# A change to a kernel

A Trainium2 kernel in raw Bass. Each change is traced through the code before it is run; then its result is given, and at the end why.

## The inputs

From the reference program:

~~~python
D_MODEL = 2048
BATCH = 1
SEQ = 512
DEPTH = 1
MLA_V_DIM = 128
MLA_HEADS = (D_MODEL // 2) // MLA_V_DIM
MLA_NOPE_DIM = 128
MLA_ROPE_DIM = 64
MLA_QK_DIM = MLA_NOPE_DIM + MLA_ROPE_DIM
Q_LORA_RANK = 512
KV_LORA_RANK = 512
ROPE_THETA = 10000.0
SWA_HEAD_DIM = 64
SWA_HEADS = (D_MODEL // 2) // SWA_HEAD_DIM
SWA_KV_HEADS = 2
SWA_GROUP = SWA_HEADS // SWA_KV_HEADS
WINDOW = 128
NUM_BUCKETS = 32
MAX_DISTANCE = 128
Q_BLOCK = 128
MIX_WIDTH = MLA_HEADS * MLA_V_DIM + SWA_HEADS * SWA_HEAD_DIM
D_FF = ((-(-8 * D_MODEL // 3)) + 255) // 256 * 256
IN_SIZES = (Q_LORA_RANK, KV_LORA_RANK, MLA_ROPE_DIM,
            SWA_HEADS * SWA_HEAD_DIM, SWA_KV_HEADS * SWA_HEAD_DIM, SWA_KV_HEADS * SWA_HEAD_DIM)
IN_WIDTH = sum(IN_SIZES)
RMS_EPS = 1e-6
NEG_INF = -1e30
kernel_name = "hymba_mla_swa_sink_t5_sandwich"
_drawn_inputs = setup_inputs
def setup_inputs(seed: int = 0) -> dict:
    key = jax.random.key(seed)
    ks = jax.random.split(key, 20)
    f32 = jnp.float32
    def w(k, shape, fan_in):
        return jax.random.normal(k, shape, f32) * fan_in ** -0.5
    def gain(k, shape):
        return 1.0 + 0.05 * jax.random.normal(k, shape, f32)
    x = jax.random.normal(ks[0], (BATCH, SEQ, D_MODEL), f32)
    positions = jnp.broadcast_to(jnp.arange(SEQ, dtype=jnp.int32)[None, :], (BATCH, SEQ))
    return {
        "x": x,
        "positions": positions,
        "g_mix_pre": gain(ks[1], (DEPTH, D_MODEL)),
        "w_in": w(ks[2], (DEPTH, D_MODEL, IN_WIDTH), D_MODEL),
        "g_cq": gain(ks[3], (DEPTH, Q_LORA_RANK)),
        "g_ckv": gain(ks[4], (DEPTH, KV_LORA_RANK)),
        "w_uq": w(ks[5], (DEPTH, Q_LORA_RANK, MLA_HEADS * MLA_QK_DIM), Q_LORA_RANK),
        "w_ukv": w(ks[6], (DEPTH, KV_LORA_RANK, MLA_HEADS * (MLA_NOPE_DIM + MLA_V_DIM)), KV_LORA_RANK),
        "sinks": 0.5 * jax.random.normal(ks[7], (DEPTH, SWA_HEADS), f32),
        "rel_bias": 0.5 * jax.random.normal(ks[8], (NUM_BUCKETS, SWA_HEADS), f32),
        "w_o": w(ks[9], (DEPTH, MIX_WIDTH, D_MODEL), MIX_WIDTH),
        "g_mix_post": gain(ks[10], (DEPTH, D_MODEL)),
        "g_ffn_pre": gain(ks[11], (DEPTH, D_MODEL)),
        "w_gate": w(ks[12], (DEPTH, D_MODEL, D_FF), D_MODEL),
        "w_up": w(ks[13], (DEPTH, D_MODEL, D_FF), D_MODEL),
        "w_down": w(ks[14], (DEPTH, D_FF, D_MODEL), D_FF),
        "g_ffn_post": gain(ks[15], (DEPTH, D_MODEL)),
    }
def setup_inputs(seed=0):
    import zlib
    import numpy as np
    out = dict(_drawn_inputs(seed))
    spreads = {}
    factors = {'sinks': 8.0}
    for name, (base, spread) in spreads.items():
        noise = np.random.default_rng([zlib.crc32(name.encode()), seed]).standard_normal(out[name].shape)
        drawn = base * np.exp(spread * noise) if base else spread * noise
        out[name] = __import__('jax').numpy.asarray(drawn.astype(out[name].dtype))
    for name, factor in factors.items():
        out[name] = (out[name] * factor).astype(out[name].dtype)
    return out
~~~

## The kernel

This version passes the check below. Parts that the changes do not touch are left out, as marked.

~~~python
import math
from contextlib import ExitStack
import numpy as np
import concourse.bass as bass
from concourse import mybir
F32 = mybir.dt.float32
F32R = mybir.dt.float32r
I32 = mybir.dt.int32
ALU = mybir.AluOpType
ACT = mybir.ActivationFunctionType
AX = mybir.AxisListType
P = 128
D = 2048
S = 512
DFF = 5632
# ... lines 16 to 42 left out
Q_FFN = Q_OUT + 16
FF_TILES = DFF // P
FF_PAIRS = FF_TILES // 2
Q_END = Q_FFN + 2 * FF_TILES
# ... lines 47 to 78 left out
def build(nc, x, positions, g_mix_pre, w_in, g_cq, g_ckv, w_uq, w_ukv, sinks, rel_bias, w_o,
          g_mix_post, g_ffn_pre, w_gate, w_up, w_down, g_ffn_post, buckets, inv_freq, out):
    ctx = ExitStack()
    with ctx:
# ... lines 83 to 171 left out
        w_b11 = sb("w_b11", 48, [P, 4, 512])
        w_b12 = sb("w_b12", 56, [P, 4, 512])
        w_b22 = sb("w_b22", 64, [P, 4, 512])
        w_b21 = sb("w_b21", 118, [P, 4, 512])
        w_t2 = sb("w_t2", 126, [P, 4, 512])
# ... lines 177 to 225 left out
        b11_in, b12_in, b22_in, b21_in = (sem(n) for n in ("b11_in", "b12_in", "b22_in", "b21_in"))
        h_in = [sem(f"h_in{f}") for f in range(7)]
        g_row_in = sem("g_row_in")
        d_sum = sem("d_sum")
        d_hi = sem("d_hi")
        d_lo = sem("d_lo")
# ... lines 232 to 277 left out
        used = sem("used")
# ... lines 279 to 330 left out
        def split_hi(q, slot):
            nc.scalar.wait_ge(raw_in[slot], (q - slot) * 8 + 16)
            if not isinstance(q, int) or q >= 2:
                nc.scalar.wait_ge(used, q - 1)
# ... lines 335 to 337 left out
        def split_lo(q, slot):
            nc.vector.wait_ge(hi_ready, q + 1)
            for hi, src, dst in split_parts(q, slot):
                last = nc.vector.tensor_tensor(dst, src, f(hi), ALU.subtract)
# ... lines 342 to 369 left out
        CHUNKS = (2, 4, 4, 4, 4, 4)
        FIRST_PAIR = [sum(CHUNKS[:c]) for c in range(len(CHUNKS) + 1)]
        ITERS = 2 * len(CHUNKS)
        PRODUCTS = 7 * ITERS
        SUM_OF = {1: 0, 2: 1, 3: 2, 6: 3}
        def product(n):
            it, f_ = divmod(n, 7)
            return it, f_, it // 2, it % 2, CHUNKS[it // 2]
        def weights_form(f_, np_):
            return (w_b11, w_b12, w_t2, w_b11, w_b22, w_b21, w_t2)[f_][:, 0:np_, :]
# ... lines 380 to 403 left out
        @block.sync
        def _(sp_):
            def fetch(q, src, view):
                if q >= 2:
                    sp_.wait_ge(lo_ready, q - 1)
                sp_.dma_start(view, src).then_inc(raw_in[q % 2], 16)
            for q, (_, _, c) in enumerate(IN_PANELS):
                fetch(q, win_v[:, :, c:c + P], k16(raw[q % 2]))
                if q == 0:
                    for n in range(4):
                        cols_n = slice(512 * n, 512 * n + 512)
                        sp_.dma_start(xin[:, :, cols_n], x_cols[:, :, cols_n]).then_inc(x_in[n], 16)
            for p in range(PAIRS):
                q = Q_MLA + 2 * p
                fetch(q, wuq_v[:, :, 384 * p:384 * p + 384], k4(raw[q % 2], 384))
                fetch(q + 1, wukv_v[:, :, 512 * p:512 * p + 512], k4(raw[(q + 1) % 2]))
            for i in range(16):
                q = Q_OUT + i
                cb, kg = i // 4, KG_ORDER[i % 4]
                fetch(q, wo_v[:, 4 * kg:4 * kg + 4, 512 * cb:512 * cb + 512], k4(raw[q % 2]))
                if i == 3:
                    sp_.wait_ge(act_l, N_MIX)
                    for t in range(TB):
                        sp_.dma_start(x1[:, t, :], x_v[t]).then_inc(x_again, 16)
            def fetch_w(c, cb, half_k, half_n, dst, done):
                j0 = FIRST_PAIR[c] + half_k * FF_PAIRS
                n0 = half_n * 1024 + cb * 512
                sp_.dma_start(dst[:, 0:CHUNKS[c], :], wd_v[:, j0:j0 + CHUNKS[c], n0:n0 + 512]).then_inc(done, 16)
            def fetch_h(c, f_):
                j0, np_ = FIRST_PAIR[c], CHUNKS[c]
                sp_.wait_ge(h_out, 16 * (j0 + np_))
                if f_ < 6:
                    sp_.dma_start(f(hfs[f_][0][:, 0:np_, :, :]).rearrange("p j h n -> p j (h n)"),
                                  h_forms[f_, :, j0:j0 + np_, :]).then_inc(h_in[f_], 16)
                else:
                    for part in range(np_ // 2):
                        sp_.dma_start(f(hfs[6][part][:, :, :, :]).rearrange("p j h n -> p j (h n)"),
                                      h_forms[6, :, j0 + 2 * part:j0 + 2 * part + 2, :]).then_inc(h_in[6], 16)
            for j in range(2 * FF_TILES):
                q = Q_FFN + j
                sp_.wait_ge(lo_ready, q - 1)
                tile_ = (j // 4) + FF_PAIRS * (j // 2 % 2)
                src = (wg_v, wu_v)[j % 2][:, :, P * tile_:P * tile_ + P]
                sp_.dma_start(k16(raw[q % 2]), src).then_inc(raw_in[q % 2], 16)
                if j >= 8 and j % 4 == 2:
                    pair_no = j // 4 - 1
                    sp_.wait_ge(h_lo, 3 * (pair_no + 1))
                    sp_.dma_start(h_forms[:, :, pair_no, :].rearrange("f p n -> p f n"),
                                  f(hst[:, :, :, :]).rearrange("p f h n -> p f (h n)")).then_inc(h_out, 16)
                if j == 6:
                    sp_.wait_ge(h_lo, 3)
                    sp_.dma_start(h_forms[:, :, 0, :].rearrange("f p n -> p f n"),
                                  f(hst[:, :, :, :]).rearrange("p f h n -> p f (h n)")).then_inc(h_out, 16)
                    sp_.wait_ge(x1_ready, 2 * TB)
                    sp_.wait_ge(x1_pool, 2 * TB)
                    sp_.wait_ge(sumsq_x, 2 * TB)
                    for t in range(TB):
                        sp_.dma_start(x1_dram[t], x1[:, t, :]).then_inc(x1_out, 16)
                if j == 40:
                    fetch_w(0, 0, 0, 0, w_b11, b11_in)
                    fetch_w(0, 0, 0, 1, w_b12, b12_in)
                if j == 44:
                    fetch_w(0, 0, 1, 1, w_b22, b22_in)
                if j == 48:
                    fetch_h(0, 0)
                    fetch_h(0, 1)
                    fetch_h(0, 2)
            sp_.wait_ge(used, Q_END)
            fetch_h(0, 3)
            fetch_w(0, 0, 1, 0, w_b21, b21_in)
            fetch_h(0, 4)
            fetch_h(0, 5)
            sp_.wait_ge(h_lo, 3 * FF_PAIRS)
            sp_.dma_start(h_forms[:, :, FF_PAIRS - 1, :].rearrange("f p n -> p f n"),
                          f(hst[:, :, :, :]).rearrange("p f h n -> p f (h n)")).then_inc(h_out, 16)
            sp_.wait_ge(h_out, 16 * FF_PAIRS)
            fetch_h(0, 6)
            for n in range(PRODUCTS + 3):
                it, f_ = divmod(n, 7)
                if it + 1 < ITERS:
# ... lines 484 to 489 stand in the diff
                            fetch_w(c, cb, 0, 0, w_b11, b11_in)
                        elif f_ == 4:
                            fetch_w(c, cb, 1, 1, w_b22, b22_in)
                        else:
                            fetch_w(c, cb, 1, 0, w_b21, b21_in)
                elif it + 1 == ITERS and f_ in (1, 3, 4, 5):
                    sp_.wait_ge(d_lo, n + 1)
                    t = (1, 3, 4, 5).index(f_)
                    sp_.dma_start(x1_row[t][:, :], x1_dram[t]).then_inc(x1_in[t], 16)
                elif it + 1 == ITERS and f_ == 2:
                    sp_.wait_ge(d_done, PRODUCTS - 6)
                    sp_.dma_start(g_row[:, :], g_ffn_post.broadcast_to([P, D])).then_inc(g_row_in, 16)
                done = n - 3
                if done >= 0 and done // 7 % 2 and done // 14 + 1 < len(CHUNKS):
                    sp_.wait_ge(d_done, done + 1)
                    fetch_h(done // 14 + 1, done % 7)
            for t in range(TB):
                sp_.wait_ge(y_ready, t + 1)
                w = shared(t).stop
                sp_.dma_start(out_v[t][:, 0:1024], x1_row[t][:, 0:1024]).then_inc(y_out, 16)
                if w < 1024:
                    sp_.dma_start(out_v[t][:, 1024 + w:D], x1_row[t][:, 1024 + w:D]).then_inc(y_out, 16)
                sp_.wait_ge(y_pool, t + 1)
                sp_.dma_start(out_v[t][:, 1024:1024 + w], x1_row[t][:, 1024:1024 + w]).then_inc(y_out, 16)
            sp_.wait_ge(y_out, 16 * (2 * TB + 1))
        @block.gpsimd
        def _(pool):
            n = [0]
            def make(ins):
                n[0] += 1
                ins.then_inc(made, 1)
            make(nc.gpsimd.memset(ident[:, :], 0.0))
            make(nc.gpsimd.memset(rot[:, :], 0.0))
            make(nc.gpsimd.memset(ones[:, :], 1.0))
            pool.wait_ge(made, 3)
            make(nc.gpsimd.memset(relaug[NUM_BUCKETS:NUM_BUCKETS + 1, :], 1.0))
            pool.wait_ge(made, 4)
            make(nc.gpsimd.affine_select(out=ident[:, :], in_=ident[:, :], compare_op=ALU.not_equal, fill=1.0,
                                         base=0, pattern=[[-1, P]], channel_multiplier=1))
            rv = rot[:, :].rearrange("p (b h r) -> p b h r", b=2, h=2)
            make(nc.gpsimd.affine_select(out=rv[:, :, 0, :], in_=rv[:, :, 0, :], compare_op=ALU.not_equal,
                                         fill=-1.0, base=-32, pattern=[[-64, 2], [-1, 32]], channel_multiplier=1))
            pool.wait_ge(made, 6)
            make(nc.gpsimd.affine_select(out=rv[:, :, 1, :], in_=rv[:, :, 1, :], compare_op=ALU.not_equal,
                                         fill=1.0, base=0, pattern=[[-64, 2], [-1, 32]], channel_multiplier=1))
            for t in (*kpad, vpad[0]):
                make(nc.gpsimd.memset(f(t[:]), 0.0))
            for latent in range(2):
                for j in range(1, KL):
                    pool.wait_ge(squares, KL * latent + j + 1)
                    if j > 1:
                        pool.wait_ge(sq_added, (KL - 1) * latent + j - 1)
                    nc.gpsimd.tensor_tensor(sq_sum[:, :], sq_sum[:, :], sqt[:, :], ALU.add).then_inc(sq_added, 1)
            pool.wait_ge(sumsq_c, 2)
            make(nc.gpsimd.memset(f(vpad[1][:]), 0.0))
            for u in range(UNITS):
                lo = unit(u)[3]
                pool.wait_ge(s_reci, u + 1)
                blk = sp[u % 4][:, :, lo:256]
                nc.gpsimd.tensor_tensor(blk, blk, stat(u, RECI).unsqueeze(2).broadcast_to([P, 4, 256 - lo]),
                                        ALU.mult).then_inc(s_norm, 1)
            pool.wait_ge(s_out, UNITS)
            pool.wait_ge(used, N_IN)
            nc.gpsimd.memset(tri[:, :], 0.0).then_inc(made_m, 1)
            pool.wait_ge(made_m, 1)
            nc.gpsimd.affine_select(out=tri[:, 384:512], in_=tri[:, 384:512], compare_op=ALU.is_ge, fill=NEG,
                                    base=0, pattern=[[-1, P]], channel_multiplier=1).then_inc(made_m, 1)
            for t in mp:
                nc.gpsimd.memset(t[:, 2, 384:512], 0.0).then_inc(made_m, 1)
            pool.wait_ge(hi_ready, Q_FFN + 1)
            pool.wait_ge(lo_ready, Q_FFN)
            hi, src, low = split_parts(Q_FFN, Q_FFN % 2)[0]
            nc.gpsimd.tensor_tensor(low, src, f(hi), ALU.subtract).then_inc(lo_ready, 1)
            pool.wait_ge(x_again, 16 * TB)
            for t in range(TB):
# ... lines 565 to 570 stand in the diff
            for it in (ITERS - 2, ITERS - 1):
                cb = it % 2
                before = 5 * (it - ITERS + 2)
                pool.wait_ge(*evictions(7 * it))
                add_into(5, 0, cb)
                pool.wait_ge(*evictions(7 * it + 2))
                add_into(2, 0, cb)
                pool.wait_ge(y_based, before + 2)
                add_into(1, 2, cb)
                pool.wait_ge(y_based, before + 3)
                add_into(4, 1, cb)
                add_into(6, 2, cb)
            for t in range(TB):
                pool.wait_ge(y_scaled, t + 1)
                pool.wait_ge(x1_in[t], 16)
                a = x1_row[t][:, 1024:2048][:, shared(t)]
                nc.gpsimd.tensor_tensor(a, a, y_part(t, 1)[:, shared(t)], ALU.add).then_inc(y_pool, 1)
        @block.scalar
        def _(act):
            def copy_hi(dst, src, scale=None):
                if scale is None:
                    nc.scalar.activation(dst, src, ACT.Copy).then_inc(act_h, 1)
                else:
                    nc.scalar.activation(dst, src, ACT.Copy, scale=scale).then_inc(act_h, 1)
            def token_squares(src, junk):
                for t in range(TB):
                    if sumsqs[0]:
                        act.wait_ge(sumsq_x, sumsqs[0])
                    nc.scalar.activation(junk[:, :], src[:, t, :], ACT.Square,
                                         accum_out=ssum[:, t:t + 1]).then_inc(sumsq_x, 1)
                    sumsqs[0] += 1
            sumsqs = [0]
            def norm_root(t, norms_before):
                for n, (t0, t1) in enumerate(NORM_GROUPS):
                    if t1 == t + 1:
                        act.wait_ge(mean_done, norms_before + n + 1)
                        nc.scalar.activation(root[:, t0:t1], mean[:, t0:t1], ACT.Sqrt).then_inc(root_done, 1)
            act.dma_start(gpre_rows[:, :], g_mix_pre[0].rearrange("(c p) -> c p", p=P)).then_inc(gpre_in, 16)
            at_row = 0
            for src in (g_ffn_pre, g_ckv, g_cq):
                rows = src[0].rearrange("(c p) -> c p", p=P)
                act.dma_start(gain_rows[at_row:at_row + rows.shape[0], :], rows).then_inc(rows_in, 16)
                at_row += rows.shape[0]
            act.dma_start(relaug[0:NUM_BUCKETS, :], rel_bias).then_inc(bias_src_in, 16)
            act.dma_start(bsel[:, :], buckets).then_inc(bias_src_in, 16)
            act.dma_start(invf, inv_freq).then_inc(cols_in, 16)
            act.dma_start(sink, sinks.broadcast_to([P, SWA_HEADS])).then_inc(cols_in, 16)
            act.wait_ge(made, 3)
            nc.scalar.activation(ss4[:, 0, 0:1], ones[:, 0:1], ACT.Copy)
            split_hi(0, 0)
            act.wait_ge(gain_cols, 1)
            for c in range(KD):
                if c == 12:
                    split_hi(1, 1)
                act.wait_ge(tr, c + 1)
                copy_hi(act_hi0[:, c, :], chunk_bank(c), gpre[:, c:c + 1])
            for n in range(4):
                act.wait_ge(x_in[n], 16)
            token_squares(xin, junk0)
            act.wait_ge(mean_done, 1)
            nc.scalar.activation(root[:, :], mean[:, :], ACT.Sqrt).then_inc(root_done, 1)
            split_hi(2, 0)
            act.wait_ge(brow_ready, 1)
            act.dma_start(bias_row, brow[:, :]).then_inc(row_out, 16)
            act.wait_ge(row_out, 16)
            act.dma_start(bias_all, bias_row.rearrange("h w -> (h w)").unsqueeze(0)
                          .broadcast_to([P, 16 * BIAS_W])).then_inc(rows_out, 16)
            act.dma_start(pos_i[:, :], positions.broadcast_to([P, S])).then_inc(pos_in, 16)
            def split_queries_hi(gh, half):
                nc.scalar.activation(qs[gh % 2][0][:, half, :], sq[:, 2 * gh + half, :],
                                     ACT.Copy).then_inc(q_hi, 1)
            def load_band(gh):
                act.dma_start(bias_t[gh % 2][:, :, :],
                              bass.AP(tensor=bias_all.tensor, offset=4 * gh * BIAS_W + 127,
                                      ap=[[16 * BIAS_W - 1, P], [BIAS_W, 4], [1, 256]])
                              ).then_inc(band_in[gh % 2], 16)
            def window(s):
                if s >= 5:
                    u = s - 5
                    gh, _, n, _ = unit(u)
# ... lines 651 to 675 left out
            for q in range(N_IN):
# ... lines 677 to 683 left out
                elif q:
# ... lines 685 to 719 left out
            act.wait_ge(used, N_IN)
# ... lines 721 to 749 left out
            def queries_hi(p, hh):
# ... lines 751 to 754 left out
                else:
                    copy_from(used, Q_MLA + 2 * p + 1, qn[0][:, 1, :], bank[2])
# ... lines 757 to 761 left out
            for p in range(PAIRS):
# ... lines 763 to 775 left out
                copy_from(used, q + 2, vn[0][:, 2:4, :], bank[7].rearrange("p (t n) -> p t n", t=2))
# ... lines 777 to 792 left out
            for i in range(16):
                q = Q_OUT + i
                if i % 4 == 3:
                    for t in range(TB):
                        if t < TB - 1:
                            act.wait_ge(o_bank, 3 * (i // 4) + t + 1)
                        else:
                            act.wait_ge(used, q + 1)
# ... lines 801 to 825 left out
            def form_hi(n):
                it, f_, c, cb, np_ = product(n)
                if n == 0:
                    act.wait_ge(x1_out, 16 * TB)
                elif n == 1:
                    act.wait_ge(lo_ready, Q_END)
                elif n == 2:
                    act.wait_ge(used, Q_END)
                elif n >= 4:
                    act.wait_ge(d_done, n - 3)
                if f_ in SUM_OF:
                    act.wait_ge(d_sum, 4 * it + SUM_OF[f_] + 1)
                elif f_ == 0:
                    act.wait_ge(b11_in, 16 * (it + 1))
                elif f_ == 4:
                    act.wait_ge(b22_in, 16 * (it + 1))
                else:
                    act.wait_ge(b21_in, 16 * (it + 1))
                nc.scalar.activation(ring_hi[n % 4][:, 0:np_, :], weights_form(f_, np_), ACT.Copy).then_inc(d_hi, 1)
            for j in range(2 * FF_TILES):
# ... lines 846 to 849 left out
                if j == 2 * FF_TILES - 1:
# ... lines 851 to 860 left out
                if j and q + 2 < Q_END:
                    split_hi(q + 2, q % 2)
                if j == 2 * FF_TILES - 3:
                    form_hi(0)
                    form_hi(1)
            def product_copy(n):
                _, f_, _, cb, _ = product(n)
# ... lines 868 to 880 left out
            for n in range(3, PRODUCTS + 3):
                if n < PRODUCTS:
# ... lines 883 to 886 left out
                if PRODUCTS - 14 <= m < PRODUCTS - 1 and m % 7 >= 4:
                    it, cb = m // 7, m // 7 % 2
                    if m % 7 == 4:
                        act.wait_ge(y_mixed, 2 * (it - ITERS + 3))
# ... lines 891 to 903 left out
            act.wait_ge(*evictions(PRODUCTS - 1))
# ... lines 905 to 910 left out
            act.wait_ge(d_added, evictions(PRODUCTS - 1)[1] + 1)
# ... lines 912 to 918 left out
        def _(dve):
# ... lines 920 to 924 left out
            def sub_lo(dst, src, hi):
                lows[0] += 1
                dve.wait_ge(act_h, lows[0])
                nc.vector.tensor_tensor(dst, src, f(hi), ALU.subtract).then_inc(act_l, 1)
            def scaled_lo(dst, src, g, hi):
                lows[0] += 1
                dve.wait_ge(act_h, lows[0])
                nc.vector.scalar_tensor_tensor(out=dst, in0=src, scalar=g, in1=f(hi), op0=ALU.mult,
                                               op1=ALU.subtract).then_inc(act_l, 1)
# ... lines 934 to 969 left out
            def turns():
# ... lines 971 to 974 left out
                link(nc.vector.tensor_scalar(kk[:, :], kk[:, :], MAGIC, None, ALU.subtract))
                link(nc.vector.tensor_scalar(kh[:, :], kk[:, :], 1.0 / 2048, MAGIC, ALU.mult, ALU.add))
                link(nc.vector.tensor_scalar(kh[:, :], kh[:, :], MAGIC, None, ALU.subtract))
# ... lines 978 to 999 left out
            def split_queries_lo(gh, half):
                dve.wait_ge(q_hi, 2 * gh + half + 1)
                nc.vector.tensor_tensor(qs[gh % 2][1][:, half, :], sq[:, 2 * gh + half, :],
                                        f(qs[gh % 2][0][:, half, :]), ALU.subtract).then_inc(q_lo, 1)
            def window(s):
# ... lines 1005 to 1034 left out
                if s >= 3:
                    u = s - 3
                    for kb, h in halves(u):
                        dve.wait_ge(s_hi, h + 1)
                        nc.vector.tensor_tensor(spt[u % 2][1][:, kb, :], half_bank(h),
                                                f(spt[u % 2][0][:, kb, :]), ALU.subtract).then_inc(s_lo, 1)
                if 4 < s < 12 and s % 4 >= 2:
                    split_queries_lo(s // 4 + 1, s % 4 - 2)
            for q in range(N_IN):
# ... lines 1044 to 1051 left out
                dve.wait_ge(used, q + 1)
                if what in ("ckv", "cq"):
                    take(craw[q // KL][:, j, :]).then_inc(taken, 1)
                elif what == "kr":
                    take(kraw[0:64, :], slice(0, 64))
                    take(kraw[64:128, :], slice(0, 64)).then_inc(taken, 1)
                elif what == "sk":
# ... lines 1059 to 1062 left out
                elif what == "sv":
# ... lines 1064 to 1124 left out
            def transposed_lo(h):
                for i, (o, w) in enumerate(PT_PARTS):
                    dve.wait_ge(m_hi, 3 * h + i + 1)
                    nc.vector.tensor_tensor(mpt[h % 2][1][:, o:o + w], bank[4 + i][:, 0:w],
                                            f(mpt[h % 2][0][:, o:o + w]), ALU.subtract).then_inc(m_lo, 1)
# ... lines 1130 to 1162 left out
                transposed_lo(2 * p + 1)
                if p < PAIRS - 1:
                    queries_lo(0)
                    queries_lo(1)
                else:
                    mix_lo(3)
            def group_rstd(t0, t1, n_squares, n_root, n_rstd, meanwhile):
                c = slice(t0, t1)
                dve.wait_ge(o_sq, n_squares)
                link(nc.vector.tensor_reduce(ssum[:, c], ss4[:, c, :], AX.X, ALU.add))
                nc.vector.tensor_scalar(mean[:, c], ssum[:, c], 1.0 / D, EPS, ALU.mult,
                                        ALU.add).then_inc(mean_done, 1)
                for t in range(t0, t1):
                    meanwhile(t)
                dve.wait_ge(root_done, n_root)
                inverse_root(mean[:, c], root[:, c], y0[:, c], yy[:, c], cc_[:, c],
                             rstd[:, c]).then_inc(rstd_ready, 1)
                dve.wait_ge(rstd_ready, n_rstd)
            mix_lo(0)
            mix_lo(1)
            for i in range(16):
                q = Q_OUT + i
                if i == 3:
                    dve.wait_ge(gpost_in, 16)
                    dve.wait_ge(x_again, 16 * TB)
                if i % 4 == 3:
                    cb = i // 4
                    for t in range(TB):
                        def take(t):
                            nc.vector.tensor_tensor(mixn[:, t, 512 * cb:512 * cb + 512], bank[4 * (cb % 2) + t],
                                                    gpost[:, 512 * cb:512 * cb + 512], ALU.mult
                                                    ).then_inc(o_taken, 1)
                        if cb < 3:
                            dve.wait_ge(o_sq, 4 * cb + t + 1)
                            take(t)
                    for n, (t0, t1) in enumerate(NORM_GROUPS if cb == 3 else ()):
                        group_rstd(t0, t1, 12 + t1, 3 + n + 1, n + 1, take)
                        for t in range(t0, t1):
                            dve.wait_ge(o_taken, O_BASE - TB + t + 1)
                            residual(mixn, t, slice(0, 512)).then_inc(x1_ready, 1)
                if i < 14:
                    split_lo(q + 2, q % 2)
            for t in range(TB):
                residual(mixn, t, slice(512, 1024)).then_inc(x1_ready, 1)
            for c in range(KD):
                if c == 8:
                    dve.wait_ge(lo_ready, Q_FFN + 1)
                    split_lo(Q_FFN + 1, (Q_FFN + 1) % 2)
                scaled_lo(act_lo[:, c, :], chunk_bank(c), gffn[:, c:c + 1], act_hi[:, c, :])
            norm_column(rcol, 2)
            split_lo(Q_FFN + 2, Q_FFN % 2)
            take_norm_row(rrow, 2)
            def form_sum(n):
                it, f_, c, cb, np_ = product(n)
                b11, b12, b22, b21, t2 = (w[:, 0:np_, :] for w in (w_b11, w_b12, w_b22, w_b21, w_t2))
                sums = 4 * it + SUM_OF[f_]
                if f_ == 1:
                    dve.wait_ge(b11_in, 16 * (it + 1))
                    dve.wait_ge(b12_in, 16 * (it + 1))
                    nc.vector.tensor_tensor(b12, b12, b11, ALU.subtract).then_inc(d_sum, 1)
                elif f_ == 2:
                    dve.wait_ge(b22_in, 16 * (it + 1))
                    dve.wait_ge(d_sum, sums)
                    if it:
                        dve.wait_ge(d_lo, 7 * it)
                    nc.vector.tensor_tensor(t2, b22, b12, ALU.subtract).then_inc(d_sum, 1)
                elif f_ == 3:
                    dve.wait_ge(d_sum, sums)
                    dve.wait_ge(d_lo, 7 * it + 1)
                    nc.vector.tensor_tensor(b11, t2, b11, ALU.subtract).then_inc(d_sum, 1)
                else:
                    dve.wait_ge(b21_in, 16 * (it + 1))
                    dve.wait_ge(d_sum, sums)
                    dve.wait_ge(d_lo, 7 * it + 3)
                    nc.vector.tensor_tensor(t2, b21, t2, ALU.subtract).then_inc(d_sum, 1)
            def form_lo(n):
                it, f_, c, cb, np_ = product(n)
                dve.wait_ge(d_hi, n + 1)
                nc.vector.tensor_tensor(ring_lo[n % 4][:, 0:np_, :], weights_form(f_, np_),
                                        f(ring_hi[n % 4][:, 0:np_, :]), ALU.subtract).then_inc(d_lo, 1)
# ... lines 1243 to 1250 stand in the diff
                    nc.vector.tensor_tensor(hp[:, i % 2, :], bank[i % 2], rrow[:, :], ALU.mult).then_inc(gated, 1)
                else:
                    part = hp[:, i % 2, :]
                    dve.wait_ge(silu_done, i + 1)
                    nc.vector.tensor_tensor(part, part, rrow[:, :], ALU.mult).then_inc(sil_normed, 1)
                    dve.wait_ge(sil_normed, i + 1)
# ... lines 1257 to 1263 stand in the diff
                    a12, a22 = hp[:, 1, 0:256], hp[:, 1, 256:512]
                    s1, s2, s3, s4 = (hs[:, m, :] for m in range(4))
                    nc.vector.tensor_tensor(s3, a11, a21, ALU.subtract).then_inc(h_sum, 1)
                    nc.vector.tensor_tensor(s1, a21, a22, ALU.add).then_inc(h_sum, 1)
                    dve.wait_ge(h_sum, 4 * (j // 4) + 1)
                    nc.vector.tensor_tensor(s2, a22, s3, ALU.subtract).then_inc(h_sum, 1)
                    dve.wait_ge(h_sum, 4 * (j // 4) + 3)
                    nc.vector.tensor_tensor(s4, a12, s2, ALU.subtract).then_inc(h_sum, 1)
                    for m, (hi, src, low) in enumerate(hi_parts()):
                        dve.wait_ge(h_hi, 3 * (j // 4) + m + 1)
                        nc.vector.tensor_tensor(low, src, f(hi), ALU.subtract).then_inc(h_lo, 1)
# ... lines 1275 to 1281 stand in the diff
                it, f_, c, cb, np_ = product(n)
                dve.wait_ge(d_done, n + 1)
                last_it = it - ITERS + 2
                if last_it >= 0 and f_ in (4, 5):
                    dve.wait_ge(y_based, 5 * last_it + (4, 1)[f_ - 4])
                if last_it >= 0 and f_ == 6:
                    dve.wait_ge(y_mixed, 2 * last_it + 1)
                a = y_of(f_, cb)
                nc.vector.tensor_tensor(a, a, pair_[product_pair(n)][:, :, :], ALU.add).then_inc(d_added, 1)
                if last_it >= 0 and f_ == 3:
                    dve.wait_ge(*evictions(n))
                    dve.wait_ge(y_based, 5 * last_it + 5)
                    b = y_of(6, cb)
                    nc.vector.tensor_tensor(b, b, a, ALU.add).then_inc(y_mixed, 1)
                    dve.wait_ge(y_mixed, 2 * last_it + 1)
                    nc.vector.tensor_tensor(a, a, y_of(1, cb), ALU.add).then_inc(y_mixed, 1)
            gains_done = [0]
            def y_times_gain(t0, half, cb, count):
                dve.wait_ge(y_sq, count)
                for t in (t0, t0 + 1):
                    a = y_part(t, half)[:, cb * 512:cb * 512 + 512]
                    g = g_row[:, half * 1024 + cb * 512:half * 1024 + cb * 512 + 512]
                    last = nc.vector.tensor_tensor(a, a, g, ALU.mult)
                gains_done[0] += 1
                last.then_inc(gained, 1)
            for n in range(3, PRODUCTS + 2):
# ... lines 1308 to 1314 stand in the diff
                if n == PRODUCTS:
                    dve.wait_ge(g_row_in, 16)
                    y_times_gain(2, 1, 0, 2)
            y_times_gain(2, 1, 1, 10)
            y_times_gain(0, 1, 0, 4)
            y_times_gain(0, 0, 0, 6)
            y_times_gain(2, 0, 0, 8)
            y_times_gain(0, 1, 1, 12)
            def y_rstd(t0, t1, n_squares, n_root, n_rstd, meanwhile=None):
                c = slice(t0, t1)
                dve.wait_ge(y_sq, n_squares)
                link(nc.vector.tensor_reduce(ssum[:, c], ss4[:, c, :], AX.X, ALU.add))
                nc.vector.tensor_scalar(mean[:, c], ssum[:, c], 1.0 / D, EPS, ALU.mult,
                                        ALU.add).then_inc(mean_done, 1)
                if meanwhile:
                    meanwhile()
                dve.wait_ge(root_done, n_root)
                inverse_root(mean[:, c], root[:, c], y0[:, c], yy[:, c], cc_[:, c],
                             rstd[:, c]).then_inc(rstd_ready, 1)
                dve.wait_ge(rstd_ready, n_rstd)
            def y_residual(t):
                dve.wait_ge(x1_in[t], 16)
                parts = [(0, slice(0, 1024))]
                if shared(t).stop < 1024:
                    parts.append((1, slice(shared(t).stop, 1024)))
                for half, a in parts:
                    dst = x1_row[t][:, half * 1024 + a.start:half * 1024 + a.stop]
                    last = nc.vector.scalar_tensor_tensor(out=dst, in0=y_part(t, half)[:, a], scalar=rstd[:, t:t + 1],
                                                          in1=dst, op0=ALU.mult, op1=ALU.add)
                last.then_inc(y_ready, 1)
            def late_piece(t):
                dve.wait_ge(d_first if t == 2 else d_done, 1 if t == 2 else PRODUCTS)
                dve.wait_ge(y_mixed, 3)
                a = y[6][:, t - 2, 512:1024]
                nc.vector.tensor_tensor(a, a, pair_[product_pair(PRODUCTS - 1)][:, t - 2, :],
                                        ALU.add).then_inc(d_added, 1)
            def late_gain(t):
                a = y[6][:, t - 2, 512:1024]
                nc.vector.tensor_tensor(a, a, g_row[:, 512:1024], ALU.mult).then_inc(gained, 1)
            y_rstd(0, 2, 14, 8, 4, lambda: y_times_gain(0, 0, 1, 14))
            late_piece(2)
            dve.wait_ge(gained, 7)
            y_residual(0)
            y_residual(1)
            y_rstd(2, 3, 15, 9, 5, lambda: late_gain(2))
            late_piece(3)
            dve.wait_ge(gained, 8)
            y_residual(2)
            y_rstd(3, 4, 16, 10, 6, lambda: late_gain(3))
            dve.wait_ge(gained, 9)
            y_residual(3)
        @block.tensor
        def _(pe):
            pe.wait_ge(made, 7)
            pe.wait_ge(gpre_in, 16)
            nc.tensor.transpose(bank[7][:, 0:KD], gpre_rows[:, :], ident[0:KD, 0:KD]).then_inc(gains_mm, 1)
            def transposed_and_multiplied(src, before, wait_src, w_panel, operand):
                hi, lo = k16(whi[w_panel % 2]), k16(wlo[w_panel % 2])
                def transpose_chunk(c):
                    wait_src(c)
                    if c >= CHUNK_BANKS:
                        pe.wait_ge(act_l, before + c - CHUNK_BANKS + 1)
                    for t in range(TB):
                        last = nc.tensor.transpose(chunk_bank(c)[:, P * t:P * t + P],
                                                   src[:, t, P * c:P * c + P], ident[:, :])
                    last.then_inc(tr, 1)
                for c in range(AHEAD):
                    transpose_chunk(c)
                for k in range(KD):
                    if k + AHEAD < KD:
                        transpose_chunk(k + AHEAD)
                    if k == 0:
                        pe.wait_ge(lo_ready, w_panel + 1)
                    pe.wait_ge(act_l, before + k + 1)
                    last = three(bank[0], (hi[:, k, :], lo[:, k, :]), (operand[0][:, k, :], operand[1][:, k, :]),
                                 k == 0, k == KD - 1)
                last.then_inc(used, 1)
            def norm_row(col, count):
                pe.wait_ge(rcol_ready, count)
                for t in range(TB):
# ... lines 1395 to 1456 left out
            for q in range(1, N_IN):
# ... lines 1458 to 1469 left out
                last.then_inc(used, 1)
# ... lines 1471 to 1496 left out
            def queries(p, hh):
# ... lines 1498 to 1505 left out
                last.then_inc((m_proj, used)[hh], 1)
# ... lines 1507 to 1513 left out
            def values_of(p, half, b):
# ... lines 1515 to 1521 left out
                last.then_inc((m_proj, used)[half], 1)
            def scores(h):
                p, hh = h // 2, h % 2
                done = N_KR + PER_PAIR * p
                for i in range(TB):
                    if hh:
                        pe.wait_ge(m_max, 4 * (h - 1) + i + 1)
                    elif i < 3:
                        pe.wait_ge(act_l, done + 3 + i)
                    elif h:
# ... lines 1532 to 1543 left out
            def transposes(h):
                pe.wait_ge(m_norm, 4 * h + 4)
                for n, blocks in enumerate((((0, 0), (0, 1), (0, 2), (0, 3)), ((1, 1), (1, 2), (1, 3)),
# ... lines 1547 to 1549 left out
                    elif n == 0:
# ... lines 1551 to 1555 left out
            def values(h):
# ... lines 1557 to 1559 left out
                elif hh:
# ... lines 1561 to 1585 left out
            for p in range(PAIRS):
# ... lines 1587 to 1612 left out
                else:
                    out_products(0, [(k, t) for k in (2, 3) for t in range(TB)]).then_inc(used, 1)
# ... lines 1615 to 1617 left out
            for i in range(1, 16):
# ... lines 1619 to 1625 left out
                out_products(i, order).then_inc(used, 1)
# ... lines 1627 to 1634 left out
            for j in range(1, 2 * FF_TILES):
# ... lines 1636 to 1644 left out
                last.then_inc(used, 1)
                if j == 1:
                    norm_row(rcol, 2)
            for n in range(PRODUCTS):
                it, f_, c, cb, np_ = product(n)
                pe.wait_ge(d_lo, n + 1)
                if cb == 0:
                    pe.wait_ge(h_in[f_], 16 * (2 * c + 1 if f_ == 6 and c else c + 1))
                if n in (2, 3):
                    pe.wait_ge(g_done, FF_TILES)
                if n >= 4:
                    pe.wait_ge(*evictions(n - 4))
                for t in range(2):
                    dst = bank[2 * product_pair(n) + t]
                    for k in range(np_):
# ... lines 1660 to 1663 left out
                        last = nc.tensor.matmul(dst, a[1], b[0], start=False, stop=k == np_ - 1)
                    if n == PRODUCTS - 1 and t == 0:
# ... lines 1666 to 1683 left out
~~~

## The check

Each version is built for the chip and then run in the instruction-level simulator with its race detector on. The run must end, and the outputs must be finite and agree with the reference within bounds. A version can fail by a data race, a semaphore race, a deadlock, NaN or inf, wrong values, a read of memory that it has not written, or a refusal by the build. The simulator fills memory that was never written with NaN and refuses most reads of bytes that still belong to an earlier tile. The race detector takes semaphore waits and drains, with what follows from them, as order. Queue order serves between TensorE's matmuls and transposes, except in the row-tile case below; on another engine it does not order a compute instruction's write after an earlier compute instruction's read, whatever the distance. It also counts as data races, when nothing orders them, two engines on one PSUM bank and 32-partition quadrant, reads included; two matmuls from different row tiles of one tiling mode into one bank and quadrant; and two Pool instructions in which different Q7 cores both read or both write the same 16 partitions, the cores being counted from each operand's start partition. A wait on an engine's compute instruction covers its earlier compute instructions. Most reads of SBUF or PSUM bytes last written under another tensor's name are refused, padding included.

## Change 1, to the kernel above

~~~diff
--- before.py
+++ after.py
@@ -484,6 +484,8 @@
                     c, cb = (it + 1) // 2, (it + 1) % 2
                     if f_ in (1, 3, 4, 5):
                         sp_.wait_ge(d_lo, n + 1)
+                        if f_ in (1, 5):
+                            sp_.wait_ge(d_sum, 4 * it + (2 if f_ == 1 else 4))
                         if f_ == 1:
                             fetch_w(c, cb, 0, 1, w_b12, b12_in)
                         elif f_ == 3:
@@ -565,6 +567,35 @@
                 for n in (2, 3):
                     pool.wait_ge(scaled, 2 * t + n - 1)
                     residual_plus(mixn, t, slice(512 * n, 512 * n + 512)).then_inc(x1_pool, 1)
+            def form_sum(n):
+                it, f_, c, cb, np_ = product(n)
+                b11, b12, b22, b21, t2 = (w[:, 0:np_, :] for w in (w_b11, w_b12, w_b22, w_b21, w_t2))
+                sums = 4 * it + SUM_OF[f_]
+                if f_ == 1:
+                    pool.wait_ge(b11_in, 16 * (it + 1))
+                    pool.wait_ge(b12_in, 16 * (it + 1))
+                    nc.gpsimd.tensor_tensor(b12, b12, b11, ALU.subtract).then_inc(d_sum, 1)
+                elif f_ == 2:
+                    pool.wait_ge(b22_in, 16 * (it + 1))
+                    pool.wait_ge(d_sum, sums)
+                    if it:
+                        pool.wait_ge(d_lo, 7 * it)
+                    nc.gpsimd.tensor_tensor(t2, b22, b12, ALU.subtract).then_inc(d_sum, 1)
+                elif f_ == 3:
+                    pool.wait_ge(d_sum, sums)
+                    pool.wait_ge(d_lo, 7 * it + 1)
+                    nc.gpsimd.tensor_tensor(b11, t2, b11, ALU.subtract).then_inc(d_sum, 1)
+                else:
+                    pool.wait_ge(b21_in, 16 * (it + 1))
+                    pool.wait_ge(d_sum, sums)
+                    pool.wait_ge(d_lo, 7 * it + 3)
+                    nc.gpsimd.tensor_tensor(t2, b21, t2, ALU.subtract).then_inc(d_sum, 1)
+            pool.wait_ge(used, Q_END - 2)
+            form_sum(1)
+            pool.wait_ge(used, Q_END)
+            for n in range(2, 7 * (ITERS - 2)):
+                if n % 7 in SUM_OF:
+                    form_sum(n)
             def add_into(dst, src, cb):
                 a, b = y[dst][:, :, 512 * cb:512 * cb + 512], y[src][:, :, 512 * cb:512 * cb + 512]
                 nc.gpsimd.tensor_tensor(a, a, b, ALU.add).then_inc(y_based, 1)
@@ -1243,8 +1274,6 @@
             for j in range(2 * FF_TILES):
                 q, i = Q_FFN + j, j // 2
                 dve.wait_ge(used, q + 1)
-                if j == 2 * FF_TILES - 1:
-                    form_sum(2)
                 if j % 4 == 0 and j:
                     dve.wait_ge(h_lo, 3 * (j // 4))
                 if j % 2 == 0:
@@ -1257,7 +1286,6 @@
                     nc.vector.tensor_tensor(part, bank[2 + i % 2], part, ALU.mult).then_inc(g_done, 1)
                 if j == 2 * FF_TILES - 1:
                     form_lo(2)
-                    form_sum(3)
                 if j % 4 == 3:
                     dve.wait_ge(g_done, i + 1)
                     a11, a21 = hp[:, 0, 0:256], hp[:, 0, 256:512]
@@ -1275,7 +1303,6 @@
                 if j and q + 2 < Q_END:
                     split_lo(q + 2, q % 2)
                 if j == 2 * FF_TILES - 3:
-                    form_sum(1)
                     form_lo(0)
                     form_lo(1)
             def product_add(n):
@@ -1308,7 +1335,7 @@
                 m = n - 3
                 if m >= 0 and not by_act(m):
                     product_add(m)
-                if n + 1 < PRODUCTS and (n + 1) % 7 in SUM_OF:
+                if 7 * (ITERS - 2) <= n + 1 < PRODUCTS and (n + 1) % 7 in SUM_OF:
                     form_sum(n + 1)
                 if n < PRODUCTS:
                     form_lo(n)
~~~

### Trace

1. The diff, hunk by hunk.
- Sync product loop: for f_ 1 and 5, a wait on `d_sum` of 4*it+2 or 4*it+4 before refilling w_b12 or w_b21.
- Pool: a `form_sum` on w_b11, w_b12, w_b22, w_b21, w_t2, with waits on the four load semaphores, `d_sum`, `d_lo` and `used`. It runs for n = 1 and n = 2..69.
- DVE FFN loop: `form_sum(2)`, `form_sum(3)` and `form_sum(1)` leave.
- DVE product loop: `form_sum(n + 1)` only for n+1 >= 70.

2. Are all sums formed exactly once? CHUNKS has 6 entries, so ITERS = 12, PRODUCTS = 84 and 7*(ITERS-2) = 70. Pool forms n = 1, then 2, 3, 6, 8, 9, 10, 13, ..., 64, 65, 66, 69, which is 40 sums over it = 0..9. DVE forms 71, 72, 73, 76, 78, 79, 80, 83, which is 8. The total of 48 equals 4*ITERS, with no gap and no repeat.

3. Two engines now increment `d_sum`. Can DVE's 41st increment come before Pool's 40th? `form_sum(71)` has f_ = 1 and waits only on b11_in and b12_in at 176. It is issued at DVE trip n = 70, after `form_lo(69)`. That instruction waits `d_hi` >= 70, and ACT's `form_hi(69)` waits `d_sum` >= 4*9+3+1 = 40. DVE has therefore followed all 40 Pool increments. Pool waits on `d_sum` only up to 39 and is past that point. Within Pool, each increment inside an iteration follows a wait on the previous one, and the first of the next iteration follows through the loads (step 4). No wait has two possible suppliers.

4. w_b12. Pool writes b12 at f_ = 1 and reads it at f_ = 2. ACT and DVE read it in form_hi and form_lo of f_ = 1. The refill for it+1 waits `d_lo` >= 7*it+2, which covers ACT (through d_hi) and DVE. That alone no longer covers the f_ = 2 read, because the read is now on Pool. The added wait of 4*it+2 is exactly the increment of the f_ = 2 sum: 2 for it = 0, 22 for it = 5, 42 for it = 10 (DVE's `form_sum(72)`). The refill is ordered, and Pool's next write of b12 waits `b12_in` at 16*(it+2), so it too follows the earlier read.

5. w_b11. It is read by sum 1 and by form_hi/form_lo 0, rewritten by sum 3, and read by form_hi/form_lo 3. Sum 3 waits `d_sum` >= 4*it+2, so sum 1 is complete, and `d_lo` >= 7*it+1, so form_lo(0), and form_hi(0) through d_hi, are complete. The refill waits `d_lo` >= 7*it+4. form_lo(3) waits for form_hi(3), which waits `d_sum` >= 4*it+3, the increment of sum 3. The missing explicit d_sum wait at f_ = 3 does no harm.

6. w_b22 and w_b21. b22 is read by sum 2 and by product 4. Its refill waits `d_lo` >= 7*it+5, and form_lo(2), earlier on DVE, already followed sum 2. b21 is read by product 5 and sum 6. `d_lo` >= 7*it+6 says nothing about sum 6 while that sum is on Pool, but the added wait of 4*it+4 does: 4, 24, 44 for it = 0, 5, 10. The load semaphores cannot climb past a pending Pool wait, since each refill follows the Pool sums that wait on the earlier count.

7. w_t2. Sum 2 writes it, sum 3 reads it, sum 6 reads and rewrites it.
- Sum 2 against the previous iteration: `d_lo` >= 7*it covers form_lo(6) and, through d_hi and d_sum, form_hi(6) and sum 6.
- Sum 6 against the read in sum 3: `d_sum` >= 4*it+3. Against product 2: `d_lo` >= 7*it+3.
- The handover: DVE's `form_sum(72)` waits d_sum 41 and d_lo 70, after Pool's `form_sum(69)`.

The GPSIMD page of the Trainium skill warns that consecutive Pool instructions are no barrier between Q7 cores. Here every dependent pair has a semaphore wait, and all operands span the same 128 partitions.

8. First use of w_t2: could its bytes (126 to 134 in the `sb` offsets) still hold something alive? Before, DVE wrote it after `used` >= Q_FFN+88 = Q_END. Pool now waits `used` >= Q_END too. That covers the matmuls and, through lo_ready, all DVE and ACT work before the last split. DVE, however, had also followed d_hi 2, hence ACT's `x1_out` wait, through form_lo(1); Pool has not. This could matter only if w_t2 lay on x1. The allocation of x1 is in left-out lines, so this stays open as a residual risk. The neighbouring w_b21 at 118 is loaded by sync with only the used wait, which suggests both lie on operand storage of the FFN matmuls.

9. First use of w_b12 on Pool: `pool.wait_ge(used, Q_END - 2)`. The old place was j = 85, where q+1 = Q_FFN+86 = Q_END-2. The value is the same, and the load waits cover the data.

10. Deadlock at the start? DVE at j = 87 blocks in `form_lo(2)` on d_hi 3. ACT's form_hi(2) needs `used` Q_END and d_sum 2. Pool's sum 2 needs `used` Q_END, b22_in 16 (loaded at j = 44), and d_sum 1. Sum 1 needs b11 and b12, loaded at j = 40. None of this needs h_lo from the blocked DVE. Sum 3 needs d_lo 1, which form_lo(0) at j = 85 gave. Sum 6 needs b21_in 16; sync fetches it after `used` Q_END and `fetch_h(0, 3)`, whose h_out of 32 comes from early pairs. Pool's earlier work in the FFN ends with x1_pool, which sync needs at j = 6, and Pool has issued that before it blocks.

11. Deadlock in the loop? At n = 1 sync waits d_sum 2, already due. At n = 5 it waits d_sum 4: sum 6 needs b21_in 16 and d_lo 3, both earlier. Middle trip it = 5: n = 36 waits d_sum 22, from sum 37, which needs b22_in 96 (refilled at n = 32) and d_lo 35. At it = 10, n = 71, DVE issues form_sum(72) before form_lo(71), so both sync waits are met together. At n = 75 the 44 comes from `form_sum(76)`, issued in trip 75 before form_lo(75). The interleaved d_done waits of fetch_h concern product n-3, whose forms are earlier. No cycle appears.

12. The last iteration. For it = 11 sync loads `x1_row[t]` after only `d_lo` at n+1. At n = 78 form_sum(79) precedes form_lo(78) on DVE; at n = 82 form_sum(83) precedes form_lo(82). A wait on d_lo covers those earlier DVE instructions, so keeping these sums on DVE keeps the order. Pool's add_into follows sum 69 and its own evictions waits; DVE needs y_based only from it = 10 on, and Pool needs nothing beyond it = 9 before that.

13. Did DVE lose an order that came with the removed waits? form_lo(0) reads b11 through d_hi 1, after ACT's b11_in wait. form_lo of the sums reads Pool's results through d_hi and then d_sum. Forms 4 and 5 go through ACT's b22_in and b21_in waits. All are closed.

14. Legality and values: the operands are fp32 in SBUF, none in PSUM, and Pool already runs `tensor_tensor` subtract in this kernel. The formulas are copied unchanged, and np_ is 2 or 4 on both sides. The SBUF page's port contention costs only time.

15. Weighing: the riskiest new access is Pool's read of w_b12 at f_ = 2 against the refill. It is closed by `sp_.wait_ge(d_sum, 4 * it + (2 if f_ == 1 else 4))`, as is b21. What remains is the unseen aliasing of w_t2 in step 8. The forecast is that the version passes.

Verdict before the run: it passes the check (chance of passing: 85 in 100).

### Result

The version passed the check. It also gave the right result on a Trainium2 chip.

## Why change 1 passed

A near version failed with a data race:

~~~text
RaceCondition: Single-core race (core 0)
WRITE(w_b21_163) without proper synchronization with prior op READ(w_b21_163) which is Pool instruction #55, but this WRITE is only synchronized with Pool instructions through #54. The current op is SDMA packets on HWDGE queue of SP (qSPDynamicHW) engines 0,1,2,3,4,5,6,7,8,9,10,11,12,13,14,15 (#179 on engine 0).
Prior Instruction I-869 :  PL TensorTensor wait:S[d_lo]>=3 out=[dt.float32@w_t2_164_set:[[2048, 128], [1, 1024]]] in=[dt.float32@w_b21_163_set:[[2048, 128], [1, 1024]], dt.float32@w_t2_164_set:[[2048, 128], [1, 1024]]] op=AluOpType.subtract  update:S[d_sum]++1
[cut]
~~~

From that version to this one:

~~~diff
--- before.py
+++ after.py
@@ -485,4 +485,6 @@
                     if f_ in (1, 3, 4, 5):
                         sp_.wait_ge(d_lo, n + 1)
+                        if f_ in (1, 5):
+                            sp_.wait_ge(d_sum, 4 * it + (2 if f_ == 1 else 4))
                         if f_ == 1:
                             fetch_w(c, cb, 0, 1, w_b12, b12_in)
~~~

The sums moved from DVE to Pool. Before, a sync wait on `d_lo` covered DVE's earlier sum reads as well. Now it covers a Pool sum only where some form depends on that sum.

The break is easiest at w_b21. `sp_.wait_ge(d_lo, n + 1)` at f_ = 5 gives 7*it+6, and no form up to f_ = 5 needs the f_ = 6 sum. The near version lacks the added wait. Its message pairs Pool instruction #55 (`wait:S[d_lo]>=3`, reading w_b21 and w_t2), which is `form_sum(6)`, with a DMA write of w_b21 ordered only through #54, likely `form_sum(3)`. Here `sp_.wait_ge(d_sum, 4 * it + (2 if f_ == 1 else 4))` waits for 4, that sum's own increment.

The w_b12 half closes the f_ = 2 read. At it = 0 another chain already covers it: sync has waited `h_lo` 66, DVE's last h_lo follows `form_lo(2)`, and that follows sum 2. From it = 1 to it = 9 only the new wait does so; that gap was not run separately. At it = 10 the sum is back on DVE, ahead of `form_lo(71)`, so `d_lo` covers it again. w_b11 and w_b22 need no addition, since form_lo(3) follows sum 3 and form_lo(2) follows sum 2.

The rule, that a wait on an engine's compute instruction covers that engine's earlier compute instructions, and another engine's only as far as waits already passed lead to them, comes from the check and the message.

The trace in hindsight. The forecast was right. Step 6 decided it: `d_lo` at 7*it+6 "says nothing about sum 6", and the value 4*it+4 closes it, exactly the pair in the near version's message. Step 4 does the same for w_b12, though step 15 ranks that read as riskiest while the run met w_b21 first.

Step 8 is false in "loaded by sync with only the used wait": `fetch_h(0, 3)` comes before that load and waits `h_out` for 16*(0+2) = 32, as step 10 itself says.

Step 3 is false in saying that the first sum of the next iteration follows the previous increment "through the loads". It waits for the w_b11 and w_b12 refills, which are issued at f_ = 3 and f_ = 1 and do not wait for the f_ = 6 sum; on Pool only queue order puts it after that sum. The slip does no harm, since the two sums share no buffer that either writes and both increments come from Pool.

Step 8 also rested on the left-out allocation of x1. The simulator pass settles that doubt for the check; the chip result was right, though a right result alone does not prove that order. The counts 40 + 8 = 48, 22, 42, 44 and 96 recount correctly.

To carry over. When reads of a DMA-refilled buffer move from one engine to another, check for each buffer whether the refill's wait depends on the moved read. If only the old engine's program order covered it, the refill needs a wait from which the moved read's completion follows, such as one on the moved instruction's own increment.
